# Operand prefetch and engine placement in the Strassen-style out projection, with deeper weight prefetch and a first-quad engine choice in the u/z layer

A Trainium2 kernel in Tile, reviewed for correctness before it was run.

## The reference

~~~python
import jax, jax.numpy as jnp
from jax import lax
import numpy as np
D_MODEL = 1024
BATCH = 1
SEQ = 1024
DEPTH = 2
N_A_LAYERS = DEPTH // 2
N_B_LAYERS = DEPTH - N_A_LAYERS
CHUNK = 128
A_WIDTH = 2 * D_MODEL
A_GROUPS = 8
A_GROUP_CH = A_WIDTH // A_GROUPS
HEAD_DIM = 64
N_Q_HEADS = D_MODEL // HEAD_DIM
N_KV_HEADS = 4
Q_PER_KV = N_Q_HEADS // N_KV_HEADS
B_WIDTH = N_Q_HEADS * HEAD_DIM
KV_WIDTH = N_KV_HEADS * HEAD_DIM
WINDOW = 128
BLOCK = 128
EPS = 1e-6
kernel_name = "yoco_gmlp_swa_sink_hybrid"
def rms_norm(x, g):
    xf = x.astype(jnp.float32)
    y = xf * lax.rsqrt(jnp.mean(xf * xf, axis=-1, keepdims=True) + EPS)
    return (y * g.astype(jnp.float32)).astype(x.dtype)
def layer_norm(x, g, b):
    xf = x.astype(jnp.float32)
    mu = jnp.mean(xf, axis=-1, keepdims=True)
    var = jnp.mean(jnp.square(xf - mu), axis=-1, keepdims=True)
    y = (xf - mu) * lax.rsqrt(var + EPS)
    return (y * g.astype(jnp.float32) + b.astype(jnp.float32)).astype(x.dtype)
def alibi_slopes(n_heads):
    return jnp.asarray(np.array([2.0 ** (-8.0 * (h + 1) / n_heads) for h in range(n_heads)], dtype=np.float32))
def gmlp_mixer(h, w_in, ln_g, ln_b, w_s, b_s, w_out):
    bsz, s_len, _ = h.shape
    u, v, z = jnp.split(h @ w_in, 3, axis=-1)
    u = jax.nn.gelu(u)
    v = layer_norm(jax.nn.gelu(v), ln_g, ln_b)
    n_chunks = s_len // CHUNK
    v = v.reshape(bsz, n_chunks, CHUNK, A_GROUPS, A_GROUP_CH)
    causal = jnp.tril(jnp.ones((CHUNK, CHUNK), dtype=bool))
    w_causal = jnp.where(causal[None], w_s, 0.0).astype(v.dtype)
    s = jnp.einsum('gts,bnsgc->bntgc', w_causal, v) + b_s.T[:, :, None].astype(v.dtype)
    s = s.reshape(bsz, s_len, A_WIDTH)
    y = u * s * jax.nn.silu(z)
    return y @ w_out
def swa_mixer(h, k, v, w_in, sinks, w_out):
    bsz, s_len, _ = h.shape
    q, z = jnp.split(h @ w_in, 2, axis=-1)
    q = q * (HEAD_DIM ** -0.5)
    n_blocks = s_len // BLOCK
    q_blocks = q.reshape(bsz, n_blocks, BLOCK, N_KV_HEADS, Q_PER_KV, HEAD_DIM).transpose(1, 0, 2, 3, 4, 5)
    pad = jnp.zeros((bsz, BLOCK, N_KV_HEADS, HEAD_DIM), k.dtype)
    k_pad = jnp.concatenate([pad, k], axis=1)
    v_pad = jnp.concatenate([pad, v], axis=1)
    r = jnp.arange(BLOCK)[:, None]
    c = jnp.arange(2 * BLOCK)[None, :]
    dist = BLOCK + r - c
    in_window = (dist >= 0) & (dist < WINDOW)
    slopes = alibi_slopes(N_Q_HEADS).reshape(N_KV_HEADS, Q_PER_KV)
    alibi = -slopes[:, :, None, None] * dist.astype(jnp.float32)
    sink = sinks.astype(jnp.float32).reshape(N_KV_HEADS, Q_PER_KV)[None, :, :, None]
    def block_fn(args):
        i, qb = args
        start = i * BLOCK
        kb = lax.dynamic_slice_in_dim(k_pad, start, 2 * BLOCK, axis=1)
        vb = lax.dynamic_slice_in_dim(v_pad, start, 2 * BLOCK, axis=1)
        logits = jnp.einsum('btkgd,bskd->bkgts', qb, kb).astype(jnp.float32) + alibi
        valid = in_window & ((start - BLOCK + c) >= 0)
        logits = jnp.where(valid, logits, -jnp.inf)
        m = jnp.maximum(jnp.max(logits, axis=-1), sink)
        p = jnp.exp(logits - m[..., None])
        denom = jnp.sum(p, axis=-1) + jnp.exp(sink - m)
        o = jnp.einsum('bkgts,bskd->btkgd', p.astype(vb.dtype), vb).astype(jnp.float32)
        o = o / denom.transpose(0, 3, 1, 2)[..., None]
        return o.astype(h.dtype)
    out = lax.map(block_fn, (jnp.arange(n_blocks), q_blocks))
    out = out.transpose(1, 0, 2, 3, 4, 5).reshape(bsz, s_len, B_WIDTH)
    y = out * jax.nn.silu(z)
    return y @ w_out
def setup_inputs(seed: int = 0) -> dict:
    key = jax.random.key(seed)
    ks = jax.random.split(key, 20)
    f32 = jnp.float32
    nrm = lambda k, shape, scale: jax.random.normal(k, shape, f32) * scale
    x = jax.random.normal(ks[0], (BATCH, SEQ, D_MODEL), f32)
    a_w_in = nrm(ks[1], (N_A_LAYERS, D_MODEL, 3 * A_WIDTH), D_MODEL ** -0.5)
    a_ln_g = 1.0 + nrm(ks[2], (N_A_LAYERS, A_WIDTH), 0.05)
    a_ln_b = nrm(ks[3], (N_A_LAYERS, A_WIDTH), 0.02)
    a_w_s = nrm(ks[4], (N_A_LAYERS, A_GROUPS, CHUNK, CHUNK), CHUNK ** -0.5)
    a_b_s = 1.0 + nrm(ks[5], (N_A_LAYERS, A_GROUPS, CHUNK), 0.1)
    a_w_out = nrm(ks[6], (N_A_LAYERS, A_WIDTH, D_MODEL), A_WIDTH ** -0.5)
    a_pre_g = 1.0 + nrm(ks[7], (N_A_LAYERS, D_MODEL), 0.05)
    a_post_g = 1.0 + nrm(ks[8], (N_A_LAYERS, D_MODEL), 0.05)
    kv_norm_g = 1.0 + nrm(ks[9], (D_MODEL,), 0.05)
    w_k = nrm(ks[10], (D_MODEL, KV_WIDTH), D_MODEL ** -0.5)
    w_v = nrm(ks[11], (D_MODEL, KV_WIDTH), D_MODEL ** -0.5)
    b_w_in = nrm(ks[12], (N_B_LAYERS, D_MODEL, 2 * B_WIDTH), D_MODEL ** -0.5)
    b_sinks = nrm(ks[13], (N_B_LAYERS, N_Q_HEADS), 0.5)
    b_w_out = nrm(ks[14], (N_B_LAYERS, B_WIDTH, D_MODEL), B_WIDTH ** -0.5)
    b_pre_g = 1.0 + nrm(ks[15], (N_B_LAYERS, D_MODEL), 0.05)
    b_post_g = 1.0 + nrm(ks[16], (N_B_LAYERS, D_MODEL), 0.05)
    return {"x": x, "a_w_in": a_w_in, "a_ln_g": a_ln_g, "a_ln_b": a_ln_b, "a_w_s": a_w_s,
            "a_b_s": a_b_s, "a_w_out": a_w_out, "a_pre_g": a_pre_g, "a_post_g": a_post_g,
            "kv_norm_g": kv_norm_g, "w_k": w_k, "w_v": w_v, "b_w_in": b_w_in, "b_sinks": b_sinks,
            "b_w_out": b_w_out, "b_pre_g": b_pre_g, "b_post_g": b_post_g}
def reference(x, a_w_in, a_ln_g, a_ln_b, a_w_s, a_b_s, a_w_out, a_pre_g, a_post_g,
              kv_norm_g, w_k, w_v, b_w_in, b_sinks, b_w_out, b_pre_g, b_post_g):
    bsz, s_len, _ = x.shape
    h = x
    k_shared = None
    v_shared = None
    for layer in range(DEPTH):
        if layer < N_A_LAYERS:
            i = layer
            y = gmlp_mixer(rms_norm(h, a_pre_g[i]), a_w_in[i], a_ln_g[i], a_ln_b[i],
                           a_w_s[i], a_b_s[i], a_w_out[i])
            h = h + rms_norm(y, a_post_g[i])
            if layer == N_A_LAYERS - 1:
                kv_in = rms_norm(h, kv_norm_g)
                k_shared = (kv_in @ w_k).reshape(bsz, s_len, N_KV_HEADS, HEAD_DIM)
                v_shared = (kv_in @ w_v).reshape(bsz, s_len, N_KV_HEADS, HEAD_DIM)
        else:
            j = layer - N_A_LAYERS
            y = swa_mixer(rms_norm(h, b_pre_g[j]), k_shared, v_shared,
                          b_w_in[j], b_sinks[j], b_w_out[j])
            h = h + rms_norm(y, b_post_g[j])
    return h
_drawn_inputs = setup_inputs
def setup_inputs(seed=0):
    import zlib
    import numpy as np
    out = dict(_drawn_inputs(seed))
    spreads = {}
    factors = {'a_ln_b': 5.672}
    for name, (base, spread) in spreads.items():
        noise = np.random.default_rng([zlib.crc32(name.encode()), seed]).standard_normal(out[name].shape)
        drawn = base * np.exp(spread * noise) if base else spread * noise
        out[name] = __import__('jax').numpy.asarray(drawn.astype(out[name].dtype))
    for name, factor in factors.items():
        out[name] = (out[name] * factor).astype(out[name].dtype)
    return out
~~~

## The kernel before

This version passed the check below.

Parts that the change does not touch are left out, as marked.

~~~python
from contextlib import ExitStack
import concourse.bass as bass
import concourse.tile as tile
from concourse import mybir
from concourse._compat import with_exitstack
F32 = mybir.dt.float32
F32R = mybir.dt.float32r
BF16 = mybir.dt.bfloat16
U32 = mybir.dt.uint32
AF = mybir.ActivationFunctionType
ALU = mybir.AluOpType
P = 128
D = 1024
S = 1024
TH = 512
NH = S // TH
KT = D // P
AW = 2048
CT = AW // P
G = 8
NB = S // P
EPS = 1e-6
G_PRE, G_LNG, G_LNB, G_KV, G_BPRE = 0, 8, 24, 40, 48
N_GAIN = 56
C_ID, C_BIAS, C_MERGE, C_PREV, C_QS = 0, 128, 640, 768, 896
N_CONST = 898
# ... lines 27 to 55 left out
):
    nc = tc.nc
    PS = bass.MemoryType.PSUM
    big = ctx.enter_context(tc.tile_pool(name="big", bufs=1))
    const = ctx.enter_context(tc.tile_pool(name="const", bufs=1))
    wpool = ctx.enter_context(tc.tile_pool(name="wpool", bufs=2))
    st = ctx.enter_context(tc.tile_pool(name="st", bufs=2))
    psum = ctx.enter_context(tc.tile_pool(name="psum", bufs=4, space=PS))
    dram = ctx.enter_context(tc.tile_pool(name="dram", bufs=1, space=bass.MemoryType.DRAM))
    def bank(tag, name):
        return psum.tile([P, 512], F32, tag=tag, name=name)
    h1d = [[dram.tile([P, D], F32, name=f"h1d{h}_{t}") for t in range(4)] for h in range(NH)]
    gn = const.tile([P, N_GAIN], F32, name="gn")
    nc.scalar.dma_start(out=gn, in_=gains)
    ident = const.tile([P, P], F32, name="ident")
    ones = const.tile([P, P], F32, name="ones")
    nc.vector.memset(ones, 1.0)
    small = const.tile([P, 5], F32, name="small")
# ... lines 74 to 76 left out
    def raw_tile(name):
        return wpool.tile([P, 1024], F32, tag="raw", name=f"raw_{name}", bufs=3)
    def wload(src, name):
        raw = raw_tile(name)
        nc.sync.dma_start(out=raw, in_=src)
        return raw
    def split(hi, lo, src):
        nc.scalar.activation(hi, src, AF.Copy)
        nc.vector.tensor_tensor(lo, src, hi.bitcast(F32), ALU.subtract)
    def split_scaled(hi, lo, src, g):
        nc.scalar.activation(hi, src, AF.Copy, scale=g)
        nc.vector.scalar_tensor_tensor(lo, src, g, hi.bitcast(F32), ALU.mult, ALU.subtract)
    class Weights:
        def __init__(self):
# ... lines 91 to 94 left out
            self.order += [(wo_b[gd, cp], "") for gd in range(2) for cp in range(4)]
            self.raw, self.done, self.at = [], [], 0
        def load(self, i):
            while len(self.raw) <= min(i, len(self.order) - 1):
                n = len(self.raw)
                src, kind = self.order[n]
                self.raw.append(wload(src, f"w{n}"))
        def split(self, i):
            while len(self.done) <= min(i, len(self.order) - 1):
                n = len(self.done)
                self.load(n)
                raw, kind = self.raw[n], self.order[n][1]
                hi = wpool.tile([P, 1024], F32R, tag="whi", name=f"whi{n}")
                lo = wpool.tile([P, 1024], F32R, tag="wlo", name=f"wlo{n}")
                halves = [slice(kk * 512, kk * 512 + 512) for kk in range(2)]
                if kind == "q":
                    rv = raw.rearrange("p (k c) -> p k c", k=KT)
                    g = gn[:, G_BPRE:G_BPRE + KT].unsqueeze(2).broadcast_to([P, KT, P])
                    nc.gpsimd.tensor_tensor(rv, rv, g, ALU.mult)
                if kind[:2] == "kv":
                    for kk, cs in enumerate(halves):
                        split_scaled(hi[:, cs], lo[:, cs], raw[:, cs], gain(G_KV, 2 * int(kind[2:]) + kk))
                else:
                    split(hi, lo, raw)
                self.done.append((hi, lo))
        def get(self):
            self.split(self.at)
            self.at += 1
            return self.done[self.at - 1]
        def ahead(self):
            self.split(self.at)
            self.load(self.at + 1)
    def gain(c, k):
        return gn[:, c + k:c + k + 1]
    weights = Weights()
    def wnext():
        w = weights.get()
        weights.ahead()
        return w
    def mm3(out, a_hi, a_lo, b_hi, b_lo, start, stop):
        nc.tensor.matmul(out, lhsT=a_hi, rhs=b_hi, start=start, stop=False, skip_group_check=True)
        nc.tensor.matmul(out, lhsT=a_hi, rhs=b_lo, start=False, stop=False, skip_group_check=True)
        nc.tensor.matmul(out, lhsT=a_lo, rhs=b_hi, start=False, stop=stop, skip_group_check=True)
    def pair(tag, name):
        return (big.tile([P, KT, TH], F32R, tag=tag + "a", name=name + "_hi"),
                big.tile([P, KT, TH], F32R, tag=tag + "b", name=name + "_lo"))
    def rstd(dst, ss, name, n=4):
        nc.vector.tensor_scalar(dst, ss, 1.0 / D, EPS, ALU.mult, ALU.add)
        nc.gpsimd.tensor_tensor(dst, dst, nhalf[:, :n], ALU.pow)
    def sumsq(acc, src, name):
        j = st.tile([P, src.shape[-1]], BF16, tag="junk", name=f"junk_{name}", bufs=1)
        nc.scalar.activation(j, src, AF.Square, accum_out=acc)
    def load_tok(src, name):
        t = st.tile([P, D], F32, tag="xt", name=name)
# ... lines 149 to 152 left out
    HT = KT // 2
    def add(out, a, b, op, eng=None):
        (eng or nc.vector).tensor_tensor(out, a, b, op)
    def copy(out, a):
        nc.scalar.activation(out, a, AF.Copy)
    def xrow(h, t):
        return x[h * TH + t * P:h * TH + (t + 1) * P, :]
    class Ring:
        def __init__(self, *places):
            self.places, self.at = places, 0
        def take(self, name):
            self.at += 1
            return self.places[(self.at - 1) % len(self.places)](name)
    def raw_of(pool, tag, bufs):
        return lambda name: pool.tile([P, 1024], F32, tag=tag, name=f"{tag}_{name}", bufs=bufs)
    def pair_of(pool, t, bufs):
        return lambda name: [pool.tile([P, 1024], F32R, tag=t + e, name=f"{t}{e}_{name}", bufs=bufs)
                             for e in ("hi", "lo")]
    def split_piece(ring, src, name):
        hi, lo = (t[:, 0:src.shape[-1]] for t in ring.take(name))
        split(hi, lo, src)
        return hi, lo
    def load(t, src):
        nc.sync.dma_start(out=t, in_=src)
        return t
    def sum_tile(name):
        return st.tile([P, 1024], F32, tag="xt", name=name)
    SLOT = {1: "P2a", 2: "P2b", 6: "P0a", 5: "P0b", 7: "P3a", 4: "P3b"}
    T = {}
    def t_alloc(m):
        if m in SLOT:
            t = big.tile([P, 2, HT, TH], F32R, tag=SLOT[m], name=f"T{m}")
            T[m] = (t[:, 0], t[:, 1])
        else:
            T[m] = tuple(big.tile([P, HT, TH], F32R, tag=f"P1_{i}", name=f"T{m}_{i}") for i in range(2))
    rx = [const.tile([P, 4], F32, name=f"rx{h}") for h in range(NH)]
    r1 = [const.tile([P, 4], F32, name=f"r1_{h}") for h in range(NH)]
    mv = const.tile([P, NB, 2], F32, name="mv")
    ve = const.tile([P, NB], F32, name="ve")
    vd = dram.tile([NB, P, AW], F32, name="vd")
    td = {m: dram.tile([8, P, TH], F32, name=f"td{m}") for m in range(1, 8)}
    def x_stats(h, raws):
        ss = const.tile([P, 4], F32, name=f"ssx{h}")
        for t in range(4):
            xs = load(raws.take(f"xs{h}_{t}"), xrow(h, t))
            sumsq(ss[:, t:t + 1], xs, f"x{h}_{t}")
            if t < 3:
# ... lines 200 to 202 left out
    bc = const.tile([P, NH, TH], F32, tag="gpost", name="bc")
# ... lines 204 to 212 left out
    uv = uv_ctx.enter_context(tc.tile_pool(name="uv", bufs=1, reuse_waits="tile"))
    def shared(i, shape, dtype, name):
        return uv.tile(shape, dtype, tag=f"shared{i}", name=name)
    def v_layer(ahead):
        vp_ctx = ExitStack()
        vp = vp_ctx.enter_context(tc.tile_pool(name="vp", bufs=1, reuse_waits="tile"))
        slots = [shared(i, [P, 4, TH], F32, f"vslot{i}") for i in range(2)]
        raws = Ring(*[raw_of(wpool, "raw", 3)] * 3, *[raw_of(vp, "vraw", 2)] * 2)
        pieces = Ring(*[pair_of(wpool, "w", 2)] * 2, pair_of(vp, "v", 1))
        xa = big.tile([P, 2, HT, TH], F32, tag="P3b", name="xa")
        xb = big.tile([P, HT, TH], F32, tag="P1_1", name="xb")
        tch = big.tile([P, HT, TH], F32, tag="P1_0", name="tch")
# ... lines 225 to 230 left out
        def x22(u, name):
            r = raws.take(name).rearrange("p (k t) -> p k t", k=2)
            src = xT[(HT + 2 * u) * P:(HT + 2 * u + 2) * P, TH:2 * TH]
            nc.sync.dma_start(out=r, in_=src.rearrange("(k p) t -> p k t", p=P))
# ... lines 235 to 238 left out
        def t_prep(m, u):
# ... lines 240 to 242 left out
            if m in (1, 2):
                l = m - 1
                src = xa[:, 0] if m == 1 else xb
                for k in ks:
                    split_scaled(T[m][0][:, k], T[m][1][:, k], src[:, k], g(l, k))
            elif m == 5:
                for k in ks:
                    nc.scalar.activation(xa[:, 0, k], xa[:, 0, k], AF.Copy, scale=g(0, k))
                    nc.vector.scalar_tensor_tensor(tch[:, k], xa[:, 1, k], g(0, k), xa[:, 0, k],
                                                   ALU.mult, ALU.subtract)
                t_split(m, u, tch[:, ks[0]:ks[0] + 2])
            elif m == 6:
                r = x22(u, f"x22a{u}")
                for i, k in enumerate(ks):
                    nc.vector.scalar_tensor_tensor(tch[:, k], r[:, i], g(1, k), tch[:, k], ALU.mult, ALU.subtract)
                t_split(m, u, tch[:, ks[0]:ks[0] + 2])
            elif m == 7:
                t = xa[:, 0, ks[0]:ks[0] + 2]
                add(t, tch[:, ks[0]:ks[0] + 2], t, ALU.subtract)
                t_split(m, u, t)
            elif m == 4:
                for k in ks:
                    nc.vector.scalar_tensor_tensor(tch[:, k], xb[:, k], g(1, k), tch[:, k], ALU.mult, ALU.subtract)
                t_split(m, u, tch[:, ks[0]:ks[0] + 2])
            else:
                r = x22(u, f"x22c{u}")
                for i, k in enumerate(ks):
                    split_scaled(T[m][0][:, k], T[m][1][:, k], r[:, i], g(1, k))
        def s_prep(Q, m, u):
            def raw(i, n):
                return load(raws.take(f"{Q}{m}{u}_{i}{n}"), wv_in[2 * Q + i, n])
            name = f"{Q}{m}{u}"
            if m in (1, 2, 4):
                return split_piece(pieces, raw(m // 4, u + 2 * (m > 1)), name)
            s = sch[:, 2 * u:2 * u + 2].rearrange("p a b -> p (a b)")
            if m == 5:
                add(s, raw(1, u), raw(1, 2 + u), ALU.add)
            elif m == 6:
                add(s, s, raw(0, u), ALU.subtract)
            elif m == 7:
                s3 = raw(1, 2 + u)
                add(s3, s3, s, ALU.subtract)
                s = s3
            else:
                add(s, raw(0, 2 + u), s, ALU.subtract)
            return split_piece(pieces, s, name)
        stats = vp.tile([P, NB, 4, 6], F32, name="bst")
        def emit(slot_, i, j, t, Q):
# ... lines 291 to 296 left out
        ORDER = (1, 2, 5, 6, 7, 4, 3)
        steps = [(Q, m, u) for Q in range(2) for m in ORDER for u in range(2)]
        ready = {}
        def prep(n):
            nonlocal sch
            if n >= len(steps):
                return
            Q, m, u = steps[n]
            if (m, u) == (5, 0):
                sch = big.tile([P, HT, TH], F32, tag="P1_2", name=f"sch{Q}")
            if Q == 0:
                t_prep(m, u)
            ready[n] = s_prep(Q, m, u)
        t_alloc(1)
        xload(xa[:, 0], 0, 0, 0, 1)
        r0 = raws.take("v0")
        load(r0[:, 0:512], wv_in[0, 0][:, 0:512])
        xload(xa[:, 0], 0, 0, 1, 1)
        load(r0[:, 512:1024], wv_in[0, 0][:, 512:1024])
        xload(xa[:, 0], 0, 0, 2, 2)
        p0 = pieces.take("v0")
        for k in range(2):
            cs = slice(k * 512, k * 512 + 512)
            nc.scalar.activation(T[1][0][:, k], xa[:, 0, k], AF.Copy, scale=g(0, k))
            nc.vector.tensor_copy(p0[0][:, cs], r0[:, cs])
            nc.vector.scalar_tensor_tensor(T[1][1][:, k], xa[:, 0, k], g(0, k), T[1][0][:, k].bitcast(F32),
                                           ALU.mult, ALU.subtract)
            nc.vector.tensor_tensor(p0[1][:, cs], r0[:, cs], p0[0][:, cs].bitcast(F32), ALU.subtract)
        ready[0] = p0
        r1_ = load(raws.take("v1"), wv_in[0, 1])
        for k in range(2, 4):
            split_scaled(T[1][0][:, k], T[1][1][:, k], xa[:, 0, k], g(0, k))
        ready[1] = split_piece(pieces, r1_, "v1")
        xload(xb, 1, 0, 0, 2)
        prep(2)
        xload(xb, 1, 0, 2, 2)
        side = chain(x_stats(0, raws), x_stats(1, raws))
# ... lines 334 to 336 left out
        for n, (Q, m, u) in enumerate(steps):
            if u == 0:
                if m == 1:
                    bank_b = [bank("mm", f"vb{Q}_{t}") for t in range(4)]
                elif m in (2, 5):
                    bank_c = [bank("s", f"vc{Q}{m}_{t}") for t in range(4)]
            ps = bank_b if m in (1, 6, 7, 4) else bank_c
            first = m in (1, 2, 5)
            hi, lo = ready.pop(n)
            for kk in range(2):
                k = 2 * u + kk
# ... lines 348 to 352 left out
            if n >= 2:
                prep(n + 2)
            if n >= len(steps) - 3:
                step(ahead)
            if n == 0:
                xload(xa[:, 1], 0, 1, 0, 2)
            elif n == 1:
                prep(3)
                xload(xa[:, 1], 0, 1, 2, 2)
            elif n >= 4:
# ... lines 363 to 365 left out
            for t in range(4):
# ... lines 367 to 373 left out
                elif m == 6:
                    if t == 0:
                        e6 = big.tile([P, 4, TH], F32, tag="P1_3", name=f"ve6_{Q}")
# ... lines 377 to 386 left out
                elif m == 3:
                    add(e6[:, t], e6[:, t], ps[t], ALU.add)
                    done(e6[:, t], e6[:, t], 0, 1, t, Q)
            late = {6: (a1, 0), 4: (e67, 1)}.get(m) if Q == 0 else None
            if late:
                for t in range(4):
# ... lines 393 to 399 left out
        nc.vector.tensor_scalar(ve, mv[:, :, 1], EPS, None, ALU.add)
        nc.gpsimd.tensor_tensor(ve, ve, nhalf[:, 0:1].broadcast_to([P, NB]), ALU.pow)
        vp_ctx.close()
    def uz_layer():
        w = pair_of(wpool, "w", 2)
        def half_of(i):
            def take(name):
                t = shared(i, [P, 2, 1024], F32R, f"uzhilo{i}_{name}")
                return [t[:, 0], t[:, 1]]
            return take
        pieces = Ring(w, half_of(0), w, half_of(1))
        slots, taken = [], [0]
        def slot():
            taken[0] += 1
            return slots[(taken[0] - 1) % len(slots)]
        quads = [(g, zz) for g in range(G) for zz in range(2)]
        raws, ops, acc = {}, {}, {}
        def fetch(q):
            if q < len(quads):
                g, zz = quads[q]
                raws[q] = [wload(wuz_in[zz, 2 * g + i], f"uz{q}_{i}") for i in range(2)]
        def prep1(q):
            if q >= len(quads):
                return
            r0, r1 = raws[q]
            ops[q] = {}
            hi, lo = split_piece(pieces, r0, f"g1_{q}")
            for i, m in enumerate((1, 2)):
                ops[q][m] = (hi[:, i * 512:(i + 1) * 512], lo[:, i * 512:(i + 1) * 512])
        def prep2(q):
            if q >= len(quads):
                return
            r0, r1 = raws[q]
            a11, a12, a21, a22 = (r[:, i * 512:(i + 1) * 512] for r in (r0, r1) for i in range(2))
            f, f2 = sum_tile(f"f{q}"), sum_tile(f"f2_{q}")
            s2, s1 = f[:, 0:512], f[:, 512:1024]
            s3, s4 = f2[:, 0:512], f2[:, 512:1024]
            add(s1, a21, a22, ALU.add, nc.gpsimd)
            add(s2, s1, a11, ALU.subtract, nc.gpsimd)
            hi, lo = split_piece(pieces, f, f"g2_{q}")
            for i, m in enumerate((6, 5)):
                ops[q][m] = (hi[:, i * 512:(i + 1) * 512], lo[:, i * 512:(i + 1) * 512])
            add(s3, a11, a21, ALU.subtract, nc.gpsimd)
            add(s4, a12, s2, ALU.subtract, nc.gpsimd)
            raws[q] = (f2, a22)
        def prep3(q):
            if q >= len(quads):
                return
            f2, a22 = raws.pop(q)
            hi, lo = split_piece(pieces, f2, f"g3_{q}")
            for i, m in enumerate((7, 3)):
                ops[q][m] = (hi[:, i * 512:(i + 1) * 512], lo[:, i * 512:(i + 1) * 512])
            ops[q][4] = split_piece(pieces, a22, f"g4_{q}")
        def product(q, m, ps, first):
            hi, lo = ops[q][m]
            for k in range(HT):
                cs = slice(k * P, (k + 1) * P)
                mm3(ps, hi[:, cs], lo[:, cs], T[m][0][:, k], T[m][1][:, k], first and k == 0, k == HT - 1)
        def scale(s, j):
            add(s, s, bc[:, j], ALU.mult)
        grp = {}
        def group_consts(g):
            d = grp[g] = {}
            d["vg"] = vg = big.tile([P, NB, 256], F32, tag="P1_2", name=f"vg{g}")
            nc.sync.dma_start(out=vg, in_=vd[:, :, g * 256:(g + 1) * 256].rearrange("n p c -> p n c"))
            d["wc"] = wc = up.tile([P, P], F32, tag="wc", name=f"wc{g}", bufs=2)
            nc.sync.dma_start(out=wc, in_=ws_t[:, g])
            bsb = up.tile([P, P], F32, tag="bsb", name=f"bsb{g}", bufs=1)
            nc.sync.dma_start(out=bsb, in_=bs[g * P:(g + 1) * P].partition_broadcast(P))
            nc.gpsimd.affine_select(wc, wc, [[1, P]], ALU.is_ge, 0.0, base=0, channel_multiplier=-1)
            ps = bank("s", f"rb{g}")[:, 0:P]
            nc.tensor.matmul(ps, lhsT=ones, rhs=wc, start=True, stop=True)
            d["t1"] = []
            for i in range(2):
                t1 = up.tile([P, P], F32, tag=f"t1{i}", name=f"t1_{g}{i}", bufs=1)
                nc.vector.scalar_tensor_tensor(t1, ps, gain(G_LNB, 2 * g + i), bsb, ALU.mult, ALU.add)
                d["t1"].append(t1)
        def normalise(g):
            vg = grp[g]["vg"]
            for n in range(NB):
                nc.vector.tensor_scalar(vg[:, n], vg[:, n], mv[:, n, 0:1], ve[:, n:n + 1], ALU.subtract, ALU.mult)
        def spatial(g, i, j):
            d = grp[g]
# ... lines 483 to 498 left out
        def sums(g):
            z = grp[g][1]
            for m, d, a, b in ((5, (0, 1), (0, 1), (0, 0)), (6, (1, 1), (1, 1), (0, 1)),
                               (7, (0, 0), (1, 1), (0, 0)), (4, (1, 0), (1, 0), (1, 1))):
                add(z[d], z[a], z[b], ALU.subtract, nc.gpsimd)
                nc.sync.dma_start(out=td[m][g], in_=z[d])
        def second(q, c):
# ... lines 506 to 516 left out
        up = up_ctx.enter_context(tc.tile_pool(name="up", bufs=1, reuse_waits="tile"))
        more = up.tile([P, 6, TH], F32, name="uz_slots")
        four = big.tile([P, 4, TH], F32, tag="P1_3", name="uz_slots4")
        slots += [more[:, i] for i in range(6)] + [four[:, i] for i in range(4)]
        group_consts(0)
        fetch(1)
        prev = None
        for q in range(len(quads) + 1):
            live = q < len(quads)
            if live:
                g, zz = quads[q]
# ... lines 528 to 533 left out
            if q > 0:
# ... lines 535 to 538 left out
                if pz:
                    finish(pg, 1, 0)
            last = q == len(quads) - 1
            if live and not last:
                second(q, c)
                prep1(q + 1)
            if q > 0:
# ... lines 546 to 548 left out
                if pz:
                    finish(pg, 0, 1)
                    sums(pg)
                    del grp[pg]
                else:
                    for i in range(2):
                        for j in range(2):
# ... lines 556 to 563 left out
            if zz:
                spatial(g, 0, 0)
                spatial(g, 0, 1)
                if not last:
                    finish(g, 0, 0)
            else:
                normalise(g)
            cc = bank("mm", f"uc{q}")
# ... lines 572 to 591 left out
    def post_gain(src, name):
        g = const.tile([P, D], F32, tag="gpost", name=name)
        nc.sync.dma_start(out=g, in_=src.partition_broadcast(P))
        return g
    def yo_alloc(tags, name):
        t = [big.tile([P, 2, D], F32, tag=f"P1_{i}", name=f"{name}_{i}") for i in tags]
        return [t[i // 2][:, i % 2] for i in range(4)]
    def load_tok(src, name):
        t = st.tile([P, D], F32, tag="xt", name=name)
# ... lines 601 to 606 left out
    def chain_a(h, yo, ss, xs=None):
        r = const.tile([P, 4], F32, tag="rpa", name=f"rpa{h}")
        nc.vector.tensor_tensor(r, ss[:, 0], ss[:, 1], ALU.add)
        rstd(r, r, f"pa{h}")
        s1 = const.tile([P, 4], F32, tag="s1", name=f"s1_{h}")
        for t in range(4):
            xt = xs[t] if xs else load_tok(xrow(h, t), f"xa{h}_{t}")
            nc.vector.scalar_tensor_tensor(yo[t], yo[t], r[:, t:t + 1], xt, ALU.mult, ALU.add)
            nc.sync.dma_start(out=h1d[h][t], in_=yo[t])
            sumsq(s1[:, t:t + 1], yo[t], f"h1{h}_{t}")
            yield
        rstd(r1[h], s1, f"h1{h}")
        yield
    def norm_h1(h, n, yo=None):
        for t in range(4):
# ... lines 622 to 624 left out
            else:
                xt = st.tile([P, D], F32, tag="xt", name=f"hb{h}_{t}")
# ... lines 627 to 633 left out
                    nc.tensor.transpose(ps[:, k], xt[:, c:c + P], ident)
                sl = (slice(None), slice(kq * 4, kq * 4 + 4), slice(t * P, (t + 1) * P))
                split(n[0][sl], n[1][sl], ps)
            yield
    def out_layer():
        op_ctx = ExitStack()
        op = op_ctx.enter_context(tc.tile_pool(name="op", bufs=1, reuse_waits="tile"))
        gp = post_gain(a_post, "gpa")
        sch = op.tile([P, 8, TH], F32, name="scho")
        hl = [big.tile([P, 4, 1024], F32R, tag=t, name=f"ohilo{t}") for t in ("P0a", "P0b")]
        more = [big.tile([P, 4, 1024], F32, tag=t, name=f"oraw{t}") for t in ("P2a", "P2b")]
        w, raw = pair_of(wpool, "w", 2), raw_of(wpool, "raw", 3)
        def at(t, i, n):
            return lambda name: [t[:, j] for j in range(i, i + n)] if n > 1 else t[:, i]
        t_raws = Ring(*[at(more[0], i, 1) for i in range(4)])
        s_raws = Ring(raw, raw, raw, *[at(more[1], i, 1) for i in range(4)])
        t_pieces = Ring(at(hl[0], 0, 2), at(hl[0], 2, 2), at(hl[1], 0, 2))
        s_pieces = Ring(w, at(hl[1], 2, 2), w)
        tmps = Ring(raw_of(op, "tmp", 2))
        def t_prep(m, u):
            t = t_raws.take(f"t{m}{u}")
            load(t.rearrange("p (a b) -> p a b", a=2), td[m][2 * u:2 * u + 2].rearrange("a p b -> p a b"))
            return split_piece(t_pieces, t, f"t{m}{u}")
        def fetch(dst, u, i, l):
            src = wo_a[i, 2 * u:2 * u + 2, :, l * 512:(l + 1) * 512]
            return load(dst.rearrange("p (c d) -> p c d", c=2), src.rearrange("c p d -> p c d"))
        def s_view(u):
            return sch[:, 2 * u:2 * u + 2].rearrange("p a b -> p (a b)")
        def s_prep(m, u):
            i, l = {1: (0, 0), 2: (0, 1), 3: (0, 1), 5: (0, 0), 6: (0, 0)}.get(m, (1, 1))
            r = s_raws.take(f"o{m}{u}")
            fetch(r, u, i, l)
            s = s_view(u)
            if m == 6:
                add(s, s, r, ALU.subtract, nc.gpsimd)
            elif m == 7:
                d = tmps.take(f"o{m}{u}")
                add(d, r, s, ALU.subtract, nc.gpsimd)
                s = d
            elif m == 5:
                d = tmps.take(f"o{m}{u}")
                add(d, s, r, ALU.add)
                s = d
            elif m == 3:
                add(s, r, s, ALU.subtract)
            else:
                s = r
            if m == 2:
                a22 = s_raws.take(f"o1_{u}")
                fetch(a22, u, 1, 1)
                add(s_view(u), s_view(u), a22, ALU.add, nc.gpsimd)
            return split_piece(s_pieces, s, f"s{m}{u}")
        steps = [(m, u) for m in (1, 2, 6, 7, 4, 5, 3) for u in range(4)]
        ready = {}
        def prep(n):
            if n < len(steps):
                ready[n] = (t_prep(*steps[n]), s_prep(*steps[n]))
        yo = [None, None]
        ss = [const.tile([P, 2, 4], F32, name=f"ssa{h}") for h in range(2)]
        side = iter(())
        half = [slice(0, 512), slice(512, 1024)]
        def done(t, i, j, dst):
            sumsq(ss[j][:, i, t:t + 1], dst, f"oa{i}{j}_{t}")
            add(dst, dst, gp[:, half[i]], ALU.mult)
        prep(0)
        prep(1)
        for u in range(4):
            fetch(s_view(u), u, 1, 0)
        for n, (m, u) in enumerate(steps):
            if (m, u) == (4, 0):
                xs = [load(op.tile([P, D], F32, tag="xo", name=f"xo{t}", bufs=2) if t > 1 else
                           st.tile([P, D], F32, tag="xt", name=f"xo{t}"), xrow(0, t)) for t in range(4)]
            if u == 0:
                if m == 1:
                    bank_b = [bank("s", f"ob_{t}") for t in range(4)]
                elif m in (2, 5):
                    bank_c = [bank("mm", f"oc{m}_{t}") for t in range(4)]
            ps = bank_b if m in (1, 6, 7, 4) else bank_c
            (thi, tlo), (shi, slo) = ready.pop(n)
            for kk in range(2):
                cs = slice(kk * 512, kk * 512 + 512)
                k = 2 * u + kk
                for t in range(4):
                    ts_ = slice(kk * 512 + t * P, kk * 512 + (t + 1) * P)
                    mm3(ps[t], thi[:, ts_], tlo[:, ts_], shi[:, cs], slo[:, cs],
                        m in (1, 2, 5) and k == 0, k == 7)
                step(side)
            prep(n + 2)
            if u < 3:
                continue
            for t in range(4):
                if m == 1:
                    if t == 0:
                        yo[0] = yo_alloc((0, 1), "yoa0")
                    copy(yo[0][t][:, half[0]], ps[t])
                elif m == 2:
                    dst = yo[0][t][:, half[0]]
                    add(dst, dst, ps[t], ALU.add)
                    done(t, 0, 0, dst)
                elif m == 6:
                    if t == 0:
                        yo[1] = yo_alloc((2, 3), "yoa1")
                    copy(yo[1][t][:, half[0]], ps[t])
                elif m == 7:
                    copy(yo[1][t][:, half[1]], ps[t])
                elif m == 4:
                    evac_out(yo[0][t], ss[0], ps[t], t, 1, gp, "oa10")
                elif m == 5:
                    dst = yo[1][t][:, half[1]]
                    add(dst, dst, ps[t], ALU.add)
                    done(t, 1, 1, dst)
                else:
                    dst = yo[1][t][:, half[0]]
                    add(dst, dst, ps[t], ALU.add)
                    done(t, 0, 1, dst)
            if m == 4:
                n0 = pair("P3", "n0")
                side = chain(chain_a(0, yo[0], ss[0], xs), iter(range(2)), norm_h1(0, n0, yo[0]))
        drain(side)
        op_ctx.close()
        return n0, yo[1], ss[1]
    warm = bank("s", "warm")
    for _ in range(11):
        nc.tensor.matmul(warm[:, 0:P], lhsT=ones, rhs=ones, start=True, stop=True)
    nc.scalar.dma_start(out=ident, in_=consts[:, C_ID:C_ID + P])
    uz = uz_layer()
    v_layer(uz)
    drain(uz)
    uv_ctx.close()
    n0, yo, ss = out_layer()
    bp = ctx.enter_context(tc.tile_pool(name="bp", bufs=1))
    bias = bp.tile([P, 4, P], F32, name="bias")
    nc.sync.dma_start(out=bias.rearrange("p a b -> p (a b)"), in_=consts[:, C_BIAS:C_BIAS + 512])
    mrg = bp.tile([P, P], F32, name="mrg")
    nc.sync.dma_start(out=mrg, in_=consts[:, C_MERGE:C_MERGE + P])
    mprev = bp.tile([P, P], F32, name="mprev")
    nc.sync.dma_start(out=mprev, in_=consts[:, C_PREV:C_PREV + P])
    neg = bp.tile([P, P], F32, name="neg")
    nc.vector.memset(neg, -1e30)
    kh = [bp.tile([P, 2, S], F32R, name=f"kh{i}") for i in range(2)]
    kl = bp.tile([P, 2, S], F32R, name="kl")
    qsc = bp.tile([P, 2], F32, name="qsc")
    nc.sync.dma_start(out=qsc, in_=consts[:, C_QS:C_QS + 2])
    snk = bp.tile([P, 4, 4], F32, name="snk")
    nc.sync.dma_start(out=snk.rearrange("p a b -> p (a b)"), in_=sinks.partition_broadcast(P))
    half = [slice(0, 64), slice(64, P)]
    vt = big.tile([P, NB, 256], F32, tag="P1_1", name="vt")
# ... lines 781 to 789 left out
    def q_phase(h, n, q):
        for m in range(8):
            ps = yield from qz_tile(h, 0, m, n)
            for par in range(2):
# ... lines 794 to 796 left out
                nc.vector.scalar_tensor_tensor(q[par][ot, m], ps[rw], g, q[par][rw, m].bitcast(F32),
                                               ALU.mult, ALU.subtract)
            yield
    def z_phase(h, n, z, m0, m1):
# ... lines 801 to 808 left out
    def kv_phase(h, n):
# ... lines 810 to 828 left out
        for i in range(2):
            for par in range(2):
                rw, ot = half[par], half[1 - par]
                nc.scalar.activation(kh[par][rw, i, hs], pk[i][rw], AF.Copy)
                nc.scalar.activation(kh[par][ot, i, hs], pk[i][rw], AF.Copy)
                nc.vector.tensor_tensor(kl[rw, i, hs], pk[i][rw], kh[par][rw, i, hs].bitcast(F32), ALU.subtract)
            nc.vector.tensor_copy(vt[:, h * 4 + 2 * i:h * 4 + 2 * i + 2].rearrange("p a b -> p (a b)"), pv[i])
    class Unit:
# ... lines 837 to 839 left out
        def scores(self):
            b, p, gp, q = self.b, self.p, self.gp, self.q
            bs_ = slice((b % 4) * P, (b % 4 + 1) * P)
            w0 = 0 if b > 0 else P
            pr = bp.tile([P, 4, P + 1], F32, tag="pr", name=f"pr{self.id}", bufs=2)
            mx = bp.tile([P, 2, 2], F32, tag="mx", name=f"mx{self.id}", bufs=2)
# ... lines 846 to 862 left out
            for par in range(2):
                ps = pss[par]
                c = ps[:, :, P:256]
                nc.vector.copy_predicated(c, mrg.bitcast(U32).unsqueeze(1).broadcast_to([P, 2, P]),
                                          ps[:, :, 0:P] if b > 0 else neg.unsqueeze(1).broadcast_to([P, 2, P]))
                kv = 2 * p + par
                for g in range(2):
# ... lines 870 to 872 left out
            nm = bp.tile([P, 2, 2], F32, tag="nm", name=f"nm{self.id}", bufs=2)
            dn = bp.tile([P, 2, 2], F32, tag="dn", name=f"dn{self.id}", bufs=2)
# ... lines 875 to 884 left out
        def transposes(self):
# ... lines 886 to 889 left out
            self.pc = pc = bp.tile([P, 4, P], F32, tag="pc", name=f"pc{self.id}")
            nc.scalar.activation(pc, ptv, AF.Copy)
            nc.gpsimd.affine_select(pc, pc, [[0, 4], [1, P]], ALU.is_ge, 0.0, base=0, channel_multiplier=-1)
            if self.b > 0:
                self.pp = bp.tile([P, 4, P], F32, tag="pp", name=f"pp{self.id}")
                nc.vector.tensor_tensor(self.pp, ptv, mprev.unsqueeze(1).broadcast_to([P, 4, P]), ALU.mult)
        def values(self):
# ... lines 897 to 910 left out
            yt = bp.tile([P, 2, P], F32, tag="pp", name=f"yt{self.id}")
# ... lines 912 to 914 left out
    def attn(h, q, z, fill, total, late=0):
        taken = [0, 0]
        n = 30 if late else 36
        def more():
            taken[0] += 1
            while taken[1] < min(total, total * taken[0] / n) + late * max(0, taken[0] - n):
                taken[1] += 1
                step(fill)
        units = [Unit(b, p, gp, q, z) for p in range(2) for gp in range(2) for b in range(4 * h, 4 * h + 4)]
        for i in range(len(units) + 2):
            if i < len(units):
                units[i].scores()
            if 0 <= i - 2:
                units[i - 2].values()
            if 0 <= i - 1 < len(units):
                units[i - 1].transposes()
            more()
            if i < len(units):
                units[i].normalise()
            more()
    def out_b0(y, yo, gp):
        ss = const.tile([P, 2, 4], F32, tag="ss", name="ssb0")
# ... lines 937 to 952 left out
    def final_rstd(h, t, ss):
        er = const.tile([P, 2], F32, tag="ef", name=f"ef{h}_{t}", bufs=2)
        e, r = er[:, 0:1], er[:, 1:2]
        nc.vector.tensor_scalar(e, ss[:, 0, t:t + 1], 1.0 / D, EPS, ALU.mult, ALU.add)
        nc.vector.tensor_scalar(r, ss[:, 1, t:t + 1], 1.0 / D, e, ALU.mult, ALU.add)
        nc.gpsimd.tensor_tensor(r, r, nhalf[:, 0:1], ALU.pow)
        return r
    def final(h, t, yo, ss, r=None):
        r = final_rstd(h, t, ss) if r is None else r
        xt = load_tok(h1d[h][t], f"hf{h}_{t}")
        for i in range(2):
            cs = slice(i * 512, i * 512 + 512)
            nc.vector.scalar_tensor_tensor(yo[:, cs], yo[:, cs], r, xt[:, cs], ALU.mult, ALU.add)
            if (h, t) == (1, 3) or i == 1:
                cs = cs if (h, t) == (1, 3) else slice(0, D)
                (nc.scalar if (h, t, i) == (1, 3, 1) else nc.sync).dma_start(
                    out=out[h * TH + t * P:h * TH + (t + 1) * P, cs], in_=yo[:, cs])
    def out_b1(y, yo, gp, ss0, yo0):
        ss = const.tile([P, 2, 4], F32, tag="ss", name="ssb1")
        for gd in range(2):
            w = pair("P2" if gd == 0 else "P0", f"wob{gd}")
            wv = [a.rearrange("p (c j) d -> p c j d", j=2) for a in w]
            for cp in range(4):
                raw = wload(wo_b[gd, cp], f"ob1_{gd}_{cp}").rearrange("p (j d) -> p j d", j=2)
                split(wv[0][:, cp], wv[1][:, cp], raw)
            for t in range(4):
                ps = bank("mm", f"ob1_{gd}_{t}")
# ... lines 980 to 985 left out
                if (gd, t) == (1, 3):
                    sumsq(ss[:, gd, t:t + 1], ps, "ob1_last")
                    r = final_rstd(1, t, ss)
                    nc.vector.tensor_tensor(yo[t][:, 512:1024], ps, gp[:, 512:1024], ALU.mult)
                else:
                    evac_out(yo[t], ss, ps, t, gd, gp, "ob1")
                if gd == 0:
# ... lines 993 to 1006 left out
    z0, z1 = ([big.tile([P, 4, TH], F32, tag=f"P1_{2 * i}", name=f"z{h}_{i}") for i in range(2)]
# ... lines 1008 to 1059 left out
def kernel(**inputs):
# ... lines 1061 to 1067 left out
    for name, a in _layouts({k: _np.asarray(v) for k, v in inputs.items()}).items():
        arrays[f"in_{name}_dram"] = a
        args.append(nc.dram_tensor(f"in_{name}_dram", a.shape, _mybir.dt.from_np(a.dtype), kind="ExternalInput").ap())
    args.append(nc.dram_tensor("out_0_dram", (S, D), F32, kind="ExternalOutput").ap())
# ... lines 1072 to 1076 left out
~~~

## The change

The change takes weight loading and weight-side sums out of the operand split in `out_layer`. A new `s_sum` runs three steps ahead of `s_prep`, so the DMA and the add are finished before the split needs them. The sums move from GpSimd to the Vector engine, some are done in place, and the freed `tmp` buffers join the ring of raw buffers. The next layer's weights are loaded earlier, the first u/z quad is summed on the Vector engine, and PSUM evacuation is emitted ahead of the next operand preparation.

~~~diff
--- before.py
+++ after.py
@@ -122,9 +122,9 @@
             self.at += 1
             return self.done[self.at - 1]
         def ahead(self):
             self.split(self.at)
-            self.load(self.at + 1)
+            self.load(self.at + 2)
     def gain(c, k):
         return gn[:, c + k:c + k + 1]
     weights = Weights()
     def wnext():
@@ -433,15 +433,16 @@
             a11, a12, a21, a22 = (r[:, i * 512:(i + 1) * 512] for r in (r0, r1) for i in range(2))
             f, f2 = sum_tile(f"f{q}"), sum_tile(f"f2_{q}")
             s2, s1 = f[:, 0:512], f[:, 512:1024]
             s3, s4 = f2[:, 0:512], f2[:, 512:1024]
-            add(s1, a21, a22, ALU.add, nc.gpsimd)
-            add(s2, s1, a11, ALU.subtract, nc.gpsimd)
+            eng = nc.gpsimd if q else nc.vector
+            add(s1, a21, a22, ALU.add, eng)
+            add(s2, s1, a11, ALU.subtract, eng)
             hi, lo = split_piece(pieces, f, f"g2_{q}")
             for i, m in enumerate((6, 5)):
                 ops[q][m] = (hi[:, i * 512:(i + 1) * 512], lo[:, i * 512:(i + 1) * 512])
-            add(s3, a11, a21, ALU.subtract, nc.gpsimd)
-            add(s4, a12, s2, ALU.subtract, nc.gpsimd)
+            add(s3, a11, a21, ALU.subtract, eng)
+            add(s4, a12, s2, ALU.subtract, eng)
             raws[q] = (f2, a22)
         def prep3(q):
             if q >= len(quads):
                 return
@@ -645,12 +646,13 @@
         w, raw = pair_of(wpool, "w", 2), raw_of(wpool, "raw", 3)
         def at(t, i, n):
             return lambda name: [t[:, j] for j in range(i, i + n)] if n > 1 else t[:, i]
         t_raws = Ring(*[at(more[0], i, 1) for i in range(4)])
-        s_raws = Ring(raw, raw, raw, *[at(more[1], i, 1) for i in range(4)])
+        own = [at(more[1], i, 1) for i in range(4)]
+        extra = raw_of(op, "tmp", 2)
+        s_raws = Ring(*(([raw] * 3 + own + [extra] * 2) * 2 + own + [raw] * 3 + [extra] * 2 + [raw] * 1 + own))
         t_pieces = Ring(at(hl[0], 0, 2), at(hl[0], 2, 2), at(hl[1], 0, 2))
-        s_pieces = Ring(w, at(hl[1], 2, 2), w)
-        tmps = Ring(raw_of(op, "tmp", 2))
+        s_pieces = Ring(at(hl[1], 2, 2), w, w)
         def t_prep(m, u):
             t = t_raws.take(f"t{m}{u}")
             load(t.rearrange("p (a b) -> p a b", a=2), td[m][2 * u:2 * u + 2].rearrange("a p b -> p a b"))
             return split_piece(t_pieces, t, f"t{m}{u}")
@@ -658,49 +660,58 @@
             src = wo_a[i, 2 * u:2 * u + 2, :, l * 512:(l + 1) * 512]
             return load(dst.rearrange("p (c d) -> p c d", c=2), src.rearrange("c p d -> p c d"))
         def s_view(u):
             return sch[:, 2 * u:2 * u + 2].rearrange("p a b -> p (a b)")
-        def s_prep(m, u):
+        summed = {}
+        def s_sum(m, u):
             i, l = {1: (0, 0), 2: (0, 1), 3: (0, 1), 5: (0, 0), 6: (0, 0)}.get(m, (1, 1))
             r = s_raws.take(f"o{m}{u}")
             fetch(r, u, i, l)
             s = s_view(u)
             if m == 6:
-                add(s, s, r, ALU.subtract, nc.gpsimd)
+                add(s, s, r, ALU.subtract)
             elif m == 7:
-                d = tmps.take(f"o{m}{u}")
-                add(d, r, s, ALU.subtract, nc.gpsimd)
-                s = d
+                add(r, r, s, ALU.subtract)
+                s = r
             elif m == 5:
-                d = tmps.take(f"o{m}{u}")
-                add(d, s, r, ALU.add)
-                s = d
+                add(r, s, r, ALU.add)
+                s = r
             elif m == 3:
                 add(s, r, s, ALU.subtract)
             else:
                 s = r
             if m == 2:
                 a22 = s_raws.take(f"o1_{u}")
                 fetch(a22, u, 1, 1)
-                add(s_view(u), s_view(u), a22, ALU.add, nc.gpsimd)
-            return split_piece(s_pieces, s, f"s{m}{u}")
+                add(s_view(u), s_view(u), a22, ALU.add)
+            summed[m, u] = s
+        def s_prep(m, u):
+            return split_piece(s_pieces, summed.pop((m, u)), f"s{m}{u}")
         steps = [(m, u) for m in (1, 2, 6, 7, 4, 5, 3) for u in range(4)]
         ready = {}
         def prep(n):
             if n < len(steps):
                 ready[n] = (t_prep(*steps[n]), s_prep(*steps[n]))
+            if n + LEAD < len(steps):
+                s_sum(*steps[n + LEAD])
+        LEAD = 3
         yo = [None, None]
         ss = [const.tile([P, 2, 4], F32, name=f"ssa{h}") for h in range(2)]
         side = iter(())
         half = [slice(0, 512), slice(512, 1024)]
         def done(t, i, j, dst):
             sumsq(ss[j][:, i, t:t + 1], dst, f"oa{i}{j}_{t}")
             add(dst, dst, gp[:, half[i]], ALU.mult)
+        for n in range(2):
+            s_sum(*steps[n])
+        s_sum(*steps[2])
         prep(0)
         prep(1)
         for u in range(4):
             fetch(s_view(u), u, 1, 0)
         for n, (m, u) in enumerate(steps):
+            if n == len(steps) - 2:
+                weights.load(2)
             if (m, u) == (4, 0):
                 xs = [load(op.tile([P, D], F32, tag="xo", name=f"xo{t}", bufs=2) if t > 1 else
                            st.tile([P, D], F32, tag="xt", name=f"xo{t}"), xrow(0, t)) for t in range(4)]
             if u == 0:
@@ -717,10 +728,10 @@
                     ts_ = slice(kk * 512 + t * P, kk * 512 + (t + 1) * P)
                     mm3(ps[t], thi[:, ts_], tlo[:, ts_], shi[:, cs], slo[:, cs],
                         m in (1, 2, 5) and k == 0, k == 7)
                 step(side)
-            prep(n + 2)
             if u < 3:
+                prep(n + 2)
                 continue
             for t in range(4):
                 if m == 1:
                     if t == 0:
@@ -745,8 +756,9 @@
                 else:
                     dst = yo[1][t][:, half[0]]
                     add(dst, dst, ps[t], ALU.add)
                     done(t, 0, 1, dst)
+            prep(n + 2)
             if m == 4:
                 n0 = pair("P3", "n0")
                 side = chain(chain_a(0, yo[0], ss[0], xs), iter(range(2)), norm_h1(0, n0, yo[0]))
         drain(side)
~~~

## The check

The check is the build for the chip, then a run in the instruction-level simulator with its race detector on. The run must end, and the outputs must be finite and agree with the reference within bounds. The ways it can end:

A. it passes
B. a data race: two accesses to the same memory (SBUF, PSUM or DRAM) that nothing orders, a PSUM bank conflict among them
C. a semaphore race: a wait that different increments can meet, or an increment or clear that is not ordered with a wait and can change what the wait sees
D. deadlock or hang: instructions wait on each other for ever, whether the build finds the cycle, the simulator stops, or the run times out
E. NaN or inf turns up in an output or on the way
F. wrong values: finite, but they differ from the reference by more than the check allows
G. a read of memory that was never written or still holds another tile's data, or an access out of bounds
H. the build refuses the kernel: no space, an operand or instruction that the hardware rules do not allow, or a check of the builder such as low-precision accumulation
I. the chip stops the program with an error

## The review, before the run

**Ring length.** The `s_raws` list has 2·(3+4+2) + 4+3+2+1+4 = 32 places. There are 28 steps plus four `a22` takes for `m == 2`, which is 32 takes, so the list never wraps.

**Slots of `raw` (3) and `tmp` (2).**
- Steps 0, 1 and 2 take `raw`. The next `raw` takes are step 6's `a22` and both of step 7's. They are emitted in `prep(3)` and `prep(4)`, after the splits of steps 0 to 2.
- `tmp` goes to step 5's `a22` and step 6's `r`, then to steps 12 and 13, then to 21 and 22. Each earlier reader is emitted before the next take.
- `own` places are slices of one tile and are ordered by tracked accesses. `own0` serves step 3 (split in `prep(3)`) and step 8 (fetched in `prep(5)`).
- No slot cycle is found, and no new space is needed.

**Weights.** `weights.load(2)` at n = 26 takes three `raw` slots. The last `raw` use, step 23, was split in `prep(23)` at n = 21. Later, `self.load(self.at + 2)` leaves two raws unread, so the third slot still circulates. This is safe in the code shown.

**Pieces.** `s_pieces` only rotates the same three places. The splits still come two steps ahead.

**u/z layer.** `eng` is the Vector engine only for q = 0. The operands are SBUF fp32 and the order is unchanged. This is safe.

**PSUM.** Moving `prep(n + 2)` behind the evacuations changes only emission order. Banks and start flags stay as they were.

**`sch`, the running sum.** This is the place that deserves the least trust.
- Its initial contents, block (1,0), come from `for u in range(4): fetch(s_view(u), u, 1, 0)`. That loop still stands after `prep(0)` and `prep(1)`.
- Its first arithmetic use is in `s_sum` for `m == 2`: `add(s_view(u), s_view(u), a22, ALU.add)`.

Tracing the prologue:
- The explicit calls run `s_sum` on steps 0, 1 and 2, all with m = 1.
- `prep(0)` ends with `s_sum(*steps[0 + LEAD])`, which is step 3, (1, 3). This is harmless.
- `prep(1)` ends with `s_sum(*steps[4])`, which is (2, 0). It adds `a22` into `s_view(0)`, that is `sch[:, 0:2]`.
- Only then does the code fetch `s_view(0)`.

So the first instruction to touch `sch[:, 0:2]` reads it before anything has written it. The old code reached step 4 only through `prep(4)` at n = 2, well after the fetches. A lead of two would have stopped at step 3 in `prep(1)`; a lead of three crosses the m = 1 / m = 2 boundary.

Dependency tracking does not rescue this. It follows program order, so the later fetch is made to wait for the add. That rules out a race and fixes the wrong order.

`sch` is 8·512·4 = 16 KiB per partition in pool `op`, opened after `uv_ctx.close()`. The closed `uv` pool held two 8 KiB `shared` tiles, and the new pool most likely lands on those bytes. The add receives its slot as the tile's first writer and reads those bytes in the same instruction. They still belong to a closed tile, so the simulator should refuse the read. Had they never been written, they would be NaN.

If the read were let through, the fetch would overwrite the result. The u = 0 part of the sum would then lack `a22`, and products 6, 7, 5 and 3 would be wrong. For u = 1 to 3, `s_sum` comes in `prep(2)` to `prep(4)`, after the fetches, and is correct.

**Other sums.** m = 6 updates `s_view` in place before its split. m = 7 and m = 5 write into `r`. m = 3 overwrites `s_view` long after step (6, u) was split. These are safe.

Chances: A 2%, B 1%, C 0%, D 3%, E 4%, F 7%, G 79%, H 4%, I 0%.

Forecast: G.

## The result

The version read memory that it had not written, or went out of bounds.

~~~text
RuntimeError: Attempt to read data for sbuf tensor scho_3837 (id: 350) accessed memory that's potentially conflicting with
  - uzhilo0_g2_15_3628 (line 215, id: 345)
~~~

## The repair

A later version passed the same check. Against the failing version:

~~~diff
--- before.py
+++ after.py
@@ -699,21 +699,21 @@
         side = iter(())
         half = [slice(0, 512), slice(512, 1024)]
         def done(t, i, j, dst):
             sumsq(ss[j][:, i, t:t + 1], dst, f"oa{i}{j}_{t}")
             add(dst, dst, gp[:, half[i]], ALU.mult)
         for n in range(2):
             s_sum(*steps[n])
         s_sum(*steps[2])
         prep(0)
-        prep(1)
         for u in range(4):
             fetch(s_view(u), u, 1, 0)
+        prep(1)
         for n, (m, u) in enumerate(steps):
             if n == len(steps) - 2:
                 weights.load(2)
             if (m, u) == (4, 0):
                 xs = [load(op.tile([P, D], F32, tag="xo", name=f"xo{t}", bufs=2) if t > 1 else
                            st.tile([P, D], F32, tag="xt", name=f"xo{t}"), xrow(0, t)) for t in range(4)]
             if u == 0:
                 if m == 1:
                     bank_b = [bank("s", f"ob_{t}") for t in range(4)]
~~~

## Why

The fault is an order of statements in the prologue of `out_layer`. `sch` carries the running weight-side sum. Its first contents, block (1,0) of `wo_a`, come from the loop `for u in range(4): fetch(s_view(u), u, 1, 0)`. In the failing version that loop stands after `prep(0)` and `prep(1)`.

The change made `prep` do more than prepare its own step. It now ends with `s_sum(*steps[n + LEAD])`, and `LEAD = 3`. The list `steps` gives each m four entries, so steps 0 to 3 have m = 1 and step 4 is (2, 0). In emission order:

1. The explicit `s_sum` calls cover steps 0, 1 and 2. With m = 1 they fetch `r` and set `s = r`, without reading or writing `sch`.
2. `prep(0)` ends in `s_sum` of step 3, (1, 3). This also leaves `sch` alone.
3. `prep(1)` ends in `s_sum` of step 4, (2, 0). It reaches `add(s_view(u), s_view(u), a22, ALU.add)` with u = 0, which reads and writes `sch[:, 0:2]`.
4. Only then does the loop fetch into `s_view(0)`.

The add in item 3 is therefore the first instruction on `sch`. A tile gets its slot at its first write, and here that instruction also reads the tile. No fetch has filled the bytes, so they still belong to whatever lay there before.

The message names that earlier owner. `scho` is the name given to `sch`. `uzhilo0_g2_15` is a `shared(0, ...)` tile from the `uv` pool. The u/z piece ring has four places and each quad takes four pieces, g1 to g4, so, taken in that order, each g2 falls on `half_of(0)`, which the `uzhilo0` in the name bears out. Number 15 is the last of the 16 quads. `uv_ctx.close()` runs just before `out_layer()`, and the `op` pool opens over freed space. `s_view(0)` is 2·512·4 = 4 KiB per partition and the `shared` tile is 8 KiB, so the single owner listed is consistent with the read of `s_view(0)`.

In the version before the change, step 4 was handled inside `prep(4)`, called at n = 2 of the main loop, after all four fetches.

The repair moves `prep(1)` below the fetch loop. Now `sch` is first written by the fetches, and the add for (2, 0) follows the fetch of `s_view(0)` in program order, so Tile orders the two. `prep(0)` may stay above the loop, because step 3 has m = 1 and never touches `sch`. The add for (2, 1) comes from `prep(2)` in the main loop, and those for u = 2 and 3 come later still. They were already behind the fetches.

This is a cure, not a silencing. It removes the early read and also the wrong result that would have followed, since the fetch no longer overwrites what the add wrote.

The repair changes no other line. The deeper `self.load(self.at + 2)`, the Vector engine for the first u/z quad, the new `s_raws` and `s_pieces` rings, the in-place sums, `weights.load(2)` and the later `prep(n + 2)` all remain in the version that passed. None of them caused this failure. `LEAD = 3` stays too; the lead was incompatible only with the old place of the fetch loop.

The message gives no step number for the refused read. That it is the add of step 4 follows from the code order and from the repair, not from the message alone.

## On a chip

Yes, by inference from the code: nothing shown here says the chip would refuse the read, so the add would use leftover bytes, and the fetch, ordered behind it, would overwrite `s_view(0)` with block (1,0) alone. The u = 0 part of the sum would lack `a22`, so products 6, 7, 5 and 3 would be finite but wrong. This rests on the code and on Tile's program-order dependencies; no chip run is shown.

## The review in hindsight

The review named the place, the mechanism and the letter. The deciding step was to number the steps and follow the prologue call by call: "`prep(1)` ends with `s_sum(*steps[4])`, which is (2, 0)", set against a fetch loop that "still stands after `prep(0)` and `prep(1)`".

It then chose between the possible symptoms. Program order rules out a race, and the first access both claims the slot and reads it, so the refused read comes before any wrong value. It expected the bytes of the closed `uv` pool's `shared` tiles, and the message names one of them. That placement was marked only as most likely, which suits what the code shows.

The ring count of 32 places against 32 takes, and the slot and engine checks, are consistent with the repaired version, which keeps those lines and passes.

## What to carry to other kernels

When work is moved ahead by a lead, write out which steps the prologue now reaches and compare them with every initialisation that still stands in its old place. Look above all at leads that cross into a step kind with a new operand, here from m = 1 to m = 2. An accumulate-in-place whose tile has no earlier write in program order reads bytes that were never filled for that tile: another tile's leftovers, or memory never written. Dependency tracking keeps the order as written, so it will not move the initialising load in front of it.
